# A change to a kernel

A Trainium2 kernel in Tile. Each change is traced through the code before it is run; then its result is given, and at the end why.

## The inputs

From the reference program:

~~~python
D_MODEL = 1024
BATCH = 1
SEQ = 2048
DEPTH = 1
CHUNK = 64
N_LEFT_CHUNKS = 8
A_HEADS = 8
A_HEAD_DIM = 64
A_WIDTH = A_HEADS * A_HEAD_DIM
REL_CLIP = 128
R_HEADS = 8
R_KEY_DIM = 64
R_VAL_DIM = 128
R_QK_WIDTH = R_HEADS * R_KEY_DIM
R_V_WIDTH = R_HEADS * R_VAL_DIM
ROPE_BASE = 10000.0
NORM_EPS = 1e-6
GN_EPS = 1e-5
NEG_INF = -1e30
IN_SPLITS = (A_WIDTH, A_WIDTH, A_WIDTH, A_WIDTH, R_QK_WIDTH, R_QK_WIDTH, R_V_WIDTH, R_V_WIDTH, D_MODEL, D_MODEL)
IN_WIDTH = 4 * A_WIDTH + 2 * R_QK_WIDTH + 2 * R_V_WIDTH + 2 * D_MODEL
kernel_name = "hybrid_chunk_attn_retention_gated"
_drawn_inputs = setup_inputs
def setup_inputs(seed: int = 0) -> dict:
    key = jax.random.key(seed)
    ks = jax.random.split(key, 10)
    x = jax.random.normal(ks[0], (BATCH, SEQ, D_MODEL), jnp.float32)
    norm_gain = 1.0 + 0.01 * jax.random.normal(ks[1], (DEPTH, D_MODEL), jnp.float32)
    w_in = jax.random.normal(ks[2], (DEPTH, D_MODEL, IN_WIDTH), jnp.float32) * D_MODEL ** -0.5
    rel_bias = 0.5 * jax.random.normal(ks[3], (DEPTH, A_HEADS, 2 * REL_CLIP + 1), jnp.float32)
    gn_gain = 1.0 + 0.01 * jax.random.normal(ks[4], (DEPTH, R_V_WIDTH), jnp.float32)
    w_out_attn = jax.random.normal(ks[5], (DEPTH, A_WIDTH, D_MODEL), jnp.float32) * A_WIDTH ** -0.5
    w_out_ret = jax.random.normal(ks[6], (DEPTH, R_V_WIDTH, D_MODEL), jnp.float32) * R_V_WIDTH ** -0.5
    w_out = jax.random.normal(ks[7], (DEPTH, D_MODEL, D_MODEL), jnp.float32) * D_MODEL ** -0.5
    final_gain = 1.0 + 0.01 * jax.random.normal(ks[8], (D_MODEL,), jnp.float32)
    return {"x": x, "norm_gain": norm_gain, "w_in": w_in, "rel_bias": rel_bias,
            "gn_gain": gn_gain, "w_out_attn": w_out_attn, "w_out_ret": w_out_ret,
            "w_out": w_out, "final_gain": final_gain}
def setup_inputs(seed=0):
    import zlib
    import numpy as np
    out = dict(_drawn_inputs(seed))
    spreads = {}
    factors = {'norm_gain': 7.951, 'rel_bias': 5.108, 'gn_gain': 8.0, 'final_gain': 5.996}
    for name, (base, spread) in spreads.items():
        noise = np.random.default_rng([zlib.crc32(name.encode()), seed]).standard_normal(out[name].shape)
        drawn = base * np.exp(spread * noise) if base else spread * noise
        out[name] = __import__('jax').numpy.asarray(drawn.astype(out[name].dtype))
    for name, factor in factors.items():
        out[name] = (out[name] * factor).astype(out[name].dtype)
    return out
~~~

## The kernel

This version passes the check below. Parts that the changes do not touch are left out, as marked.

~~~python
from collections import deque
from contextlib import ExitStack
import numpy as np
import concourse.bass as bass
import concourse.tile as tile
from concourse import mybir
from concourse._compat import with_exitstack
from concourse.masks import make_identity
F32 = mybir.dt.float32
F32R = mybir.dt.float32r
BF16 = mybir.dt.bfloat16
I32 = mybir.dt.int32
AF = mybir.ActivationFunctionType
ALU = mybir.AluOpType
AX = mybir.AxisListType
PSUM = bass.MemoryType.PSUM
DRAM = bass.MemoryType.DRAM
P = 128
SEQ = 2048
DM = 1024
CHUNK = 64
HEADS = 8
HD = 64
DV = 128
B = 512
NB = SEQ // B
T = 256
WIN = 640
ROPE_BASE = 10000.0
NORM_EPS = 1e-6
GN_EPS = 1e-5
MASK = 1e30
RSQRT_MAGIC = 1597463007.0
C_QA, C_KA, C_VA, C_GA = 0, 512, 1024, 1536
C_QR, C_KR, C_VR, C_GR = 2048, 2560, 3072, 4096
C_MA, C_MR = 5120, 6144
ORDERS = {"p": (0, 4, 1, 2, 3, 5, 6), "g": (0, 1, 3, 2, 4, 5, 6)}
ORDERS["h"] = (0, 5, 1, 2, 4, 3, 6)
ORDERS["f"] = LAST = (0, 3, 1, 2, 4, 5, 6)
ORDERS["s"], ORDERS["o"], ORDERS["l"] = (0, 4, 3, 1, 2, 5, 6), (0, 4, 1, 2, 3, 5, 6), (0, 4, 1, 2, 5, 6, 3)
AHEAD = 3
PARTS = 8
RAWS = 3
SUMS = 3
# ... lines 45 to 51 stand in the diff
ATT_FILLS = (1.0, 1.0)
PV_LAG = 3
RET_FILLS = (1.9, 2.2)
ROT_LATE = 10
PUT = 6
RAW_LEADS = (9, 8)
ROW_LEADS = (8, 7, 6, 5)
TR_LATER = 16
YR_0 = (2, 10, 1)
YR_1 = (102, 15, 2)
ONE = 31
@with_exitstack
def hybrid_kernel(
    ctx: ExitStack,
    tc: tile.TileContext,
    x: bass.AP,
    norm_gain: bass.AP,
    w_in: bass.AP,
    rel_rev: bass.AP,
    gn_gain: bass.AP,
    w_out_attn: bass.AP,
    w_out_ret: bass.AP,
    w_out: bass.AP,
    final_gain: bass.AP,
    rot_k: bass.AP,
    rot_q: bass.AP,
    dmask: bass.AP,
    kdecay: bass.AP,
    onehot: bass.AP,
    out: bass.AP,
):
    nc = tc.nc
    gammas = [1.0 - 2.0 ** (-5.0 - h) for h in range(HEADS)]
    const = ctx.enter_context(tc.tile_pool(name="const", bufs=1))
    res = ctx.enter_context(tc.tile_pool(name="res", bufs=1))
    wp = ctx.enter_context(tc.tile_pool(name="wp", bufs=1))
    small = ctx.enter_context(tc.tile_pool(name="small", bufs=4))
    ps_acc = ctx.enter_context(tc.tile_pool(name="ps_acc", bufs=4, space=PSUM))
    dram = ctx.enter_context(tc.tile_pool(name="dram", bufs=1, space=DRAM))
    phase = [None]
    epool, xpool = [None], [None]
    def r32(ap):
        return ap.bitcast(F32)
    def ACC(name):
        return ps_acc.tile([P, 512], F32, tag="acc", name=name)
    def C(name, dt=F32):
        return wp.tile([P, 512], dt, tag="c", bufs=CS, name=name)
    def E(name, dt=F32, shape=(P, 512)):
        return epool[0].tile(list(shape), dt, tag="e", name=name)
    def TR(name):
        return xpool[0].tile([P, 512], F32, tag="tr", name=name)
    def D(name, shape, dt=F32):
        return dram.tile(list(shape), dt, name=name)
    def open_phase(name, e_bufs, tr_bufs=0):
        st = ExitStack()
        phase[0] = st
        epool[0] = st.enter_context(tc.tile_pool(name=f"e_{name}", bufs=e_bufs, reuse_waits="tile"))
        if tr_bufs:
            xpool[0] = st.enter_context(
                tc.tile_pool(name=f"tr_{name}", bufs=tr_bufs, space=PSUM, reuse_waits="tile")
            )
        return st
    class Ordered:
        def __init__(self, engine):
            self.engine = engine
        def __getattr__(self, name):
            op = getattr(self.engine, name)
            def call(*a, **k):
                return tc.keep_in_program_order(op(*a, **k))
            return call
    strict = [True]
    class Sometimes(Ordered):
        def __getattr__(self, name):
            return super().__getattr__(name) if strict[0] else getattr(self.engine, name)
    pe, act, dve, pool = Ordered(nc.tensor), Sometimes(nc.scalar), Sometimes(nc.vector), Sometimes(nc.gpsimd)
    dma = Ordered(nc.sync).dma_start
    ident = const.tile([P, P], F32, name="ident")
    make_identity(nc, ident)
    gn = const.tile([P, HEADS], F32, name="gn")
    ng = const.tile([P, 8], F32, name="ng")
    NOH = 2 * ONE + 1
    ohr = const.tile([P, NOH], F32R, name="ohr")
    R = [
        [res.tile([P, 4, B], F32R, tag=f"r{m}{n}", name=f"r{m}{n}") for n in range(2)]
        for m in range(7)
    ]
    cscr = [D(f"cs_{m}", [4, P, B]) for m in range(7)]
    qascr = [[D(f"qas_{p}_{b}", [P, 2, 2, T], F32R) for b in range(NB)] for p in range(4)]
    kascr = [[D(f"kas_{h}_{b}", [P, B], F32R) for b in range(NB)] for h in range(HEADS)]
    vascr = [[D(f"vas_{h}_{b}", [P, B], F32R) for b in range(NB)] for h in range(HEADS)]
# ... lines 142 to 145 left out
    uascr = [[D(f"uas_{p}_{b}", [P, B]) for b in range(NB)] for p in range(4)]
    oascr = [[D(f"oas_{p}_{b}", [P, B]) for b in range(NB)] for p in range(4)]
    urscr = [[D(f"urs_{h}_{b}", [P, B]) for b in range(NB)] for h in range(HEADS)]
    orscr = [[D(f"ors_{p}_{b}", [2, P, B]) for b in range(NB)] for p in range(4)]
    yrscr = [D(f"yrs_{h}", [P, B]) for h in range(HEADS)]
    mascr = [[D(f"mas_{d}_{b}", [P, B]) for b in range(NB)] for d in range(8)]
    mrscr = [[D(f"mrs_{d}_{b}", [P, B]) for b in range(NB)] for d in range(8)]
    tascr = [[D(f"tas_{d}_{b}", [P, B]) for b in range(NB)] for d in range(8)]
    mxscr = [D(f"mxs_{b}", [8, P, B]) for b in range(NB)]
# ... lines 155 to 157 left out
    rsscr = [D(f"rss_{s}", [32, B]) for s in range(2)]
# ... lines 159 to 170 left out
        for _ in range(3):
# ... lines 172 to 189 left out
    def later(n, fn):
        order[0] += 1
        deferred.append((steps[0] + n, order[0], fn, free[0]))
        deferred.sort(key=lambda e: e[:2])
    def emit(at=0):
        _, _, fn, was = deferred.pop(at)
# ... lines 196 to 198 left out
    def put(lag, dst, src):
        later(lag, lambda: dma(dst, src))
    def soon(n, fn):
        later(n, fn) if ahead[0] else fn()
    def flush():
        while at := [n for n, e in enumerate(deferred) if not e[3]]:
            emit(at[0])
    class Chunk:
        def __init__(self, job, c):
            self.job, self.c = job, c
            self.raw, self.parts, self.b = None, {}, None
            self.ps, self.started, self.done, self.got = {}, set(), set(), {}
        def load(self, js=None):
            self.raw = self.raw or []
            for j in range(self.job.kh) if js is None else js:
                raw = wp.tile([P, 4, T], F32, tag="raw", bufs=RAWS, name=f"raw_{self.job.name}_{self.c}_{j}")
                (dma if self.job.resident else act.dma_start)(raw, self.job.stream(self.c, j))
                self.raw.append(raw)
        def half(self, j, c):
            if self.job.paired[self.c]:
                return self.raw[j].rearrange("p k (i h c) -> p k h i c", i=4, h=2)[:, :, c]
            return self.raw[j][:, :, c * P:(c + 1) * P]
        def shaped(self, t):
            return t.rearrange("p k (i c) -> p k i c", i=4) if self.job.paired[self.c] else t
        def make(self, key, src, eng):
            name = f"{self.job.name}_{self.c}_{key}"
# ... lines 225 to 228 left out
            self.parts[key] = ws
        def matmuls(self, o, ws, rs, start, stop):
            for k in range(4):
                mm = lambda a, b, first, last: pe.matmul(
                    o, a[:, k, :], b[:, k, :], start=first, stop=last, skip_group_check=True
# ... lines 234 to 245 left out
    SUM_AT = {
# ... lines 247 to 249 left out
        "first": {0: ("t1",), 3: ("t2",), 2: ("t3",), 5: ("t4",)},
# ... lines 251 to 257 left out
    class Strassen(Chunk):
# ... lines 259 to 261 left out
        def sum(self, dst, one, two, ring=None):
# ... lines 263 to 272 left out
        def before(self):
# ... lines 274 to 276 left out
            for k, q in enumerate(((1, 1), (1, 0), (0, 1), (0, 0)) if last else ((0, 0), (1, 1), (1, 0), (0, 1))):
                later(1 + 3 * k, lambda q=q: load(q))
        def sums(self, n):
            if self.b is None and len(self.raw or ()) == 2:
                self.b = {f"b{j + 1}{c + 1}": self.half(j, c) for j in range(2) for c in range(2)}
            for s in SUMS_OF:
                if s[0] in SUM_AT[self.job.orders[self.c] if strict[0] else "loose"].get(n, ()):
# ... lines 284 to 293 left out
        def product(self, n):
# ... lines 295 to 297 left out
            first = bank not in self.started
            self.started.add(bank)
            if self.c == len(job.chunks) - 1 and job.name == "out" and n == 3:
                yield from self.ending(o, self.parts.pop(n), R[m])
                return
            yield from self.matmuls(o, self.parts.pop(n), R[m], first, True)
# ... lines 304 to 332 left out
        def ending(self, o, ws, rs):
            os = o[:, 0:T], ACC("ps_out_end")[:, 0:T]
            for h in range(2):
                cs = slice(T * h, T * h + T)
                for k in range(4):
                    for n, (i, j) in enumerate(((0, 0), (0, 1), (1, 0))):
                        pe.matmul(
                            os[h], ws[i][:, k, :], rs[j][:, k, cs],
                            start=h == 1 and k + n == 0, stop=k == 3 and n == 2, skip_group_check=True,
# ... lines 342 to 356 left out
    class Rows(Strassen):
# ... lines 358 to 386 left out
        def prepare(self, at):
# ... lines 388 to 397 left out
            self.parts[at] = wh, wl
            *dsts, half = self.SUMS_AFTER.get(2 * ORDERS["g"].index(n) + kk, (0,))
            for dst in dsts:
                self.made(dst, half)
        def product(self, at):
            n, kk = at
            m, _, bank = PRODUCTS[n]
            wh, wl = self.parts.pop(at)
            for side in self.sides:
                o = side.bank(bank)
                first = bank not in side.started and kk == 0
                for k in range(2):
                    for t in range(2):
                        tok = slice((2 * side.a + t) * P, (2 * side.a + t + 1) * P)
                        rh, rl = (R[m][i][:, 2 * kk + k, tok] for i in range(2))
                        for q, (r, w) in enumerate(((rh, wh), (rh, wl), (rl, wh))):
                            pe.matmul(
                                o[:, t * T:(t + 1) * T], r, w[:, k, :],
                                start=first and k + t + q == 0, stop=kk == 1 and k + t + q == 4,
                                skip_group_check=True,
# ... lines 418 to 425 left out
    class Plain(Chunk):
        def at(self, n):
            kh = self.job.kh
            return n // (2 * kh), n // kh % 2, n % kh
        def prepare(self, n):
            c, i, j = self.at(n)
            if i == 0:
                self.make((c, j), self.half(j, c), dve)
        def product(self, n):
            job = self.job
            c, i, j = self.at(n)
            ws = self.parts[c, j] if i == 0 else self.parts.pop((c, j))
            o = self.bank((c, i))
            yield from self.matmuls(o, ws, R[job.resident[i, j]], j == 0, j == job.kh - 1)
            if j == job.kh - 1:
# ... lines 441 to 444 left out
    class Front(Chunk):
        def prepare(self, n):
# ... lines 447 to 450 left out
            ws = [R[m][part][:, slot, :].rearrange("p (k c) -> p k c", k=4) for part in range(2)]
# ... lines 452 to 454 left out
            self.parts[j, c] = ws
        def product(self, n):
            i, j, c = n
            o = self.bank((i, c))
            yield from self.matmuls(o, self.parts[j, c], R[((0, 1), (6, 2))[i][j]], j == 0, j == 1)
            if j:
                self.job.epilogue(self.c, i, c, o, True)
    class Job:
        def __init__(self, name, n, stream, epilogue, lo_pool=(), kh=2, resident=None, before=None, front=0, rows=()):
            self.name, self.kh, self.stream, self.epilogue = name, kh, stream, epilogue
            self.resident, self.lo_pool, self.before, self.front = resident, lo_pool, before, front
            self.paired = [False] * n
            self.when = 0 if not resident else 2 * (kh - 1)
            self.lead = 1 if not resident else kh
# ... lines 469 to 471 left out
            per = range(4 * kh) if resident else ORDERS[name[0]]
# ... lines 473 to 477 left out
            if name == "p1":
                self.orders[:2] = "first", "second"
# ... lines 480 to 505 left out
    def dense(jobs):
        chunks = [ch for job in jobs for ch in job.chunks]
        following = dict(zip(chunks, chunks[1:]))
        starts = [k for k, (job, ch, n) in enumerate(seq) if isinstance(ch, Plain) and ch.at(n)[2] == 0]
        count, begins = {}, {}
        for at, (job, ch, n) in enumerate(seq):
            if isinstance(ch, Strassen):
                begins.setdefault(ch, at)
        sooner = {at - lead: (ch, [j]) for ch, at in begins.items()
                  for j, lead in enumerate(ROW_LEADS if isinstance(ch, Rows) else RAW_LEADS)}
        one, two_, three = jobs[2].chunks[:3]
# ... lines 517 to 520 left out
        at = begins[one]
        sooner[at - 8], sooner[at - 5] = (one, [0]), (one, [1])
        first_out = jobs[-1].chunks[0]
        at = begins[first_out]
# ... lines 525 to 527 left out
        operands = {begins[ch] - 2: ch for ch in begins if ch.job.before}
        for at, (job, ch, n) in enumerate(seq):
            free[0] = job.name[0] == "g"
            count[ch] = count.get(ch, 0) + 1
# ... lines 532 to 546 left out
            for fn in hooks.get((job.name, ch.c, n), ()):
# ... lines 548 to 575 left out
    def start_up():
# ... lines 577 to 582 left out
        left, right = slice(0, P), slice(P, T)
# ... lines 584 to 586 left out
        def rows(xs, tok, t):
            for f in range(2):
                (act.dma_start if f and not tok else dma)(
                    xs[t][f], x[0, tok + t * P:tok + (t + 1) * P, 512 * f:512 * f + 512]
                )
        def quarter(c, key):
            j, h = int(key[1]) - 1, int(key[2]) - 1
            dma(ch[c].b[key], w_cols(w_in, jobs[0].cols[c], 2, j)[:, :, h * P:(h + 1) * P])
# ... lines 595 to 622 left out
        lower = epool[0].tile([P, 4, T], F32, tag="late", bufs=2, name="lower")
        ch[1].b.update({"b21": lower[:, :, left], "b22": lower[:, :, right]})
# ... lines 625 to 628 left out
        one = small.tile([P, 1], F32, tag="one", bufs=1, name="one")
# ... lines 630 to 634 left out
        rows(xb, B, 0)
        rows(xb, B, 1)
        for c in range(2):
            quarter(c, "b21")
            quarter(c, "b22")
            rows(xb, B, 2 + c)
# ... lines 641 to 739 left out
    def second_half(at):
        ss = small.tile([P, 8, 2], F32, tag="ss8", bufs=1, name="ss8")
        rs = small.tile([P, 8], F32, tag="rs8", bufs=1, name="rs8")
        def norm(t):
            xs = [E(f"xn_{t}_{f}") for f in range(2)]
            for f in range(2):
                dma(xs[f], x[0, 2 * B + t * P:2 * B + (t + 1) * P, 512 * f:512 * f + 512])
# ... lines 747 to 758 left out
        def piece(k):
            tiles = {}
            def fetch(i, f):
                a = tiles[i, f] = E(f"xs_{k}_{i}_{f}", shape=(P, 4, P))
                rows = x[0, (2 + i) * B:(3 + i) * B, 512 * f + k * P:512 * f + (k + 1) * P]
                dma(a, rows.rearrange("(t p) c -> p t c", p=P))
# ... lines 765 to 779 left out
            def first():
# ... lines 781 to 802 left out
            later(26, first)
# ... lines 804 to 807 left out
    def refill(m, k, src, lag):
        wh, wl = R[m][0][:, k, :], R[m][1][:, k, :]
        dma(r32(wl), src)
# ... lines 811 to 813 left out
        m, at = PRODUCTS[n][0], LAST.index(n)
# ... lines 815 to 826 left out
    def two(name, shape=(P, 512)):
# ... lines 828 to 839 left out
    def ep_ka(cc, b, j, src, ps):
        p = 2 * cc + j
        def go():
            kh, kl = two(f"ka_{b}_{p}")
            act.copy(kh, src)
            def rest():
                dve.tensor_tensor(kl, src, r32(kh), ALU.subtract)
                for i in range(2):
                    put(PUT, r32(kascr[2 * p + i][b][0:64, :]), r32(kh[64 * i:64 * i + 64, :]))
                    put(PUT, r32(kascr[2 * p + i][b][64:128, :]), r32(kl[64 * i:64 * i + 64, :]))
# ... lines 850 to 857 left out
    def ep_va(cc, b, j, src, ps, a):
        parts = src.rearrange("p (t q u d) -> p q u t d", t=2, q=2, u=2)
        vt = []
        def high(q):
            vt.append(E(f"vat_{b}_{a}_{j}_{q}", F32R, (P, 2, 2, P)))
            act.copy(vt[q][:, :, :, 0:HD], parts[:, q])
        def low(q):
            dve.tensor_tensor(vt[q][:, :, :, HD:P], parts[:, q], r32(vt[q][:, :, :, 0:HD]), ALU.subtract)
# ... lines 866 to 872 left out
    def load_tables(kind, cc, b):
        two_ = (rot_k[cc], kdecay[cc]) if kind == "k" else (rot_q[0, cc], rot_q[1, cc])
        tables[kind, cc, b] = [E(f"cs_{kind}_{cc}_{b}_{n}") for n in range(2)]
        for t, src in zip(tables[kind, cc, b], two_):
            dma(t, src[:, b * B:(b + 1) * B])
    firsts = {}
    def ep_rotated(kind):
        def epilogue(cc, b, j, src, ps):
# ... lines 881 to 884 left out
            j0, a0 = firsts.pop((kind, cc, b))
            xs = [a, a0] if j0 else [a0, a]
# ... lines 887 to 893 left out
            def both(n):
                dve.tensor_tensor(xs[n], xs[n], ts[n], ALU.add if n else ALU.subtract)
            late = 0 if b % 2 else ROT_LATE
            for n in range(2):
                later(late + 1 + n, lambda n=n: cross(n))
                later(late + 3 + 2 * n, lambda n=n: own(n))
                later(late + 4 + 2 * n, lambda n=n: both(n))
# ... lines 901 to 976 left out
    def projection(name, s, kinds, lo_pool=(), front=0):
        rows = [c for c, (col, _, _) in enumerate(kinds) if col in (C_VA, C_VR)]
        cols = [col + (2 * T if c in rows else T) * cc for c, (col, _, cc) in enumerate(kinds)]
        def epilogue(c, i, j, src, ps, *a):
            kinds[c][1](kinds[c][2], 2 * s + i, j, src, ps, *a)
        for c, (col, _, cc) in enumerate(kinds):
# ... lines 983 to 988 left out
        job.paired = [col in (C_KR, C_QR) for col, _, _ in kinds]
# ... lines 990 to 1003 left out
    def finish_yr(h, b, m, lead, hold=0):
        a, u, r = (E(f"{n}_{h}_{b}") for n in ("yr", "yv", "rb"))
        dma(a, orscr[h // 2][b][h % 2])
        dma(u, urscr[h][b])
        dma(r, rsscr[b // 2][8 * b + h].rearrange("(o d) -> o d", o=1).broadcast_to([P, B]))
# ... lines 1009 to 1016 left out
        at = max(lead + 5, hold - steps[0])
# ... lines 1018 to 1022 left out
    def before_ba(s):
        def load(c, i, j):
            d, b = 2 * c + j, 2 * s + i
            g = C(f"ga_{d}_{b}")
            dma(g, mascr[d][b])
# ... lines 1028 to 1034 left out
    def before_br(s):
        def load(c, i, j):
            d, b = 2 * c + j, 2 * s + i
            g, ta = C(f"gr_{d}_{b}"), C(f"ta_{d}_{b}")
            dma(g, mrscr[d][b])
            dma(ta, tascr[d][b])
# ... lines 1041 to 1050 left out
    def fill_wo(k):
        a = {}
        for i, j in ((0, 0), (1, 0), (1, 1), (0, 1)):
            a[i, j] = E(f"wo_{i}_{j}_{k}")
            row = (4 * j + k) * P
            dma(a[i, j], w_out[0, row:row + P, 512 * i:512 * i + 512])
# ... lines 1057 to 1064 left out
            dve.tensor_tensor(s2, s3, a[1, 1], ALU.add)
        def rest():
            dve.tensor_tensor(s4, a[0, 1], s2, ALU.subtract)
            place(1, a[0, 1])
            dve.tensor_tensor(a[1, 0], a[1, 0], a[1, 1], ALU.add)
            place(3, a[1, 0])
        later(10, sums)
        later(13, rest)
    def place_wo(m, first, every):
        for k in range(4):
            def low(k=k):
                dve.tensor_tensor(R[m][1][:, k, :], wo[m, k], r32(R[m][0][:, k, :]), ALU.subtract)
            later(first + every * k, lambda k=k: act.copy(R[m][0][:, k, :], wo[m, k]))
            later(first + every * k + 2, low)
    def mx_stream(c, j):
        b, u = c // 2, c % 2
        return mxscr[b][4 * j:4 * j + 4, :, T * u:T * u + T].rearrange("k p t -> p k t")
    rows_out, tiny = {}, []
    def before_out(c, i, j):
        t = 2 * c + j
        xr, fg = E(f"xr_{t}_{i}"), E(f"fg_{t}_{i}")
        dma(xr, x[0, t * P:(t + 1) * P, 512 * i:512 * i + 512])
        dma(
            fg, final_gain[512 * i:512 * i + 512].rearrange("(o d) -> o d", o=1).broadcast_to([P, 512]),
        )
        return xr, fg
    def ep_out(c, i, j, src, ps, half=None):
        t = 2 * c + j
        got = jobs[-1].chunks[c].got
        xr, fg = whole = got[i, j]
        if half is not None:
            xr, fg = (a[:, T * half:T * half + T] for a in whole)
        if c not in rows_out:
            rows_out[c] = ({}, small.tile([P, 2, 3], F32, tag="fs", bufs=3, name=f"fs_{c}"))
        tiles, fs = rows_out[c]
        last = c == SEQ // T - 1
        def added():
            dve.scalar_tensor_tensor(xr, src, 0.25, xr, ALU.mult, ALU.add)
            later(1, squares)
        def squares():
            junk = E(f"jk_{t}_{i}_{half or 0}", BF16)[:, 0:xr.shape[-1]]
            at = 2 if half == 0 else i
            act.activation(junk, xr, AF.Square, scale=DM ** -0.5, accum_out=fs[:, j, at:at + 1])
            pool.tensor_tensor(fg, xr, fg, ALU.mult)
            if half == 0:
                later(1, lambda: dve.tensor_tensor(fs[:, j, 1:2], fs[:, j, 1:2], fs[:, j, 2:3], ALU.add))
                return
            tiles[j, i] = whole[1]
            if len(tiles) == 4:
                finish()
        def finish():
            if not tiny:
                tiny.append(TR("tiny"))
            y = tiny[0][:, 0:2]
            r, tmp, v = (small.tile([P, 2], F32, tag=f"f{n}", bufs=2, name=f"f{n}_{c}") for n in "rtv")
            def first():
                dve.scalar_tensor_tensor(v, fs[:, :, 0], NORM_EPS, fs[:, :, 1], ALU.add, ALU.add)
                act.activation(tmp, v, AF.Sqrt)
            def scaled(j, f):
                a, w = tiles[j, f], r[:, j:j + 1]
                if last and not j:
                    dve.tensor_scalar(a, a, w, None, ALU.mult)
                elif last and f:
                    pool.tensor_scalar(a, a, w, 1.0, ALU.mult, ALU.mult)
                else:
                    act.mul(a, a, w)
                dst = out[0, (2 * c + j) * P:(2 * c + j + 1) * P, 512 * f:512 * f + 512]
                if last:
                    (act.dma_start if j else dma)(dst, a)
                else:
                    put(4, dst, a)
            later(3, first)
            later(5, lambda: refine(v, y, tmp, r))
            for k in range(4):
                later(7 + k, lambda k=k: scaled(k // 2, k % 2))
        added() if ps else later(1, added)
    def attention(s, sbp, ps_wide):
        ATT_FILL = ATT_FILLS[s]
        wide = ps_wide.tile([P, 1536], F32, tag="wide", name="wide")
        po = ps_wide.tile([P, 512], F32, tag="po", name="po")
# ... lines 1145 to 1154 stand in the diff
        def load_vs(h, b):
            if s and b == 2:
                load_v(h, 1)
            load_v(h, b)
        def load_q(h, b, un):
            q = E(f"qa_{h}_{b}_{un}", F32R, (P, 2, T))
            rows = qascr[h // 2][b][64 * (h % 2):64 * (h % 2) + 64, un]
            for half in range(2):
# ... lines 1163 to 1169 stand in the diff
            bt = sbp.tile([P, WIN], F32, tag="bt", bufs=2, name=f"bt_{h}")
            if s:
                near = bt[:, 384:640]
                dma(near, bandscr[h])
            else:
                near = E(f"near_{h}")[:, 0:256]
                dma(near, bass.AP(tensor=row.tensor, offset=row.offset, ap=[[1, P], [1, 256]]))
            bts[h] = bt, near
        def turn_bias(h):
            bt, near = bts[h]
            bts[h] = bt
            edge = near[:, 0:1] if s else near[:, 255:256]
            def far():
                for n in range(3):
                    act.copy(bt[:, P * n:P * n + P], edge.broadcast_to([P, P]))
            def close():
                if not s:
                    act.copy(bt[:, 384:640], near[:, ::-1])
                    pool.memset(bt[0:64, WIN - 64:WIN], MASK)
                    put(4, bandscr[h], bt[:, 384:640])
                pool.memset(bt[64:128, 0:64], MASK)
            later(1, close)
            later(0, far)
        def soft(h, b, t):
            un, a = divmod(t, 2)
            nm = f"{h}_{b}_{t}"
            if b > 0:
                s0, c0 = ((P, 384), (WIN + P, 256))[a]
                parts = [(0, c0), (c0, WIN)]
                w, k0 = WIN, t * P
            else:
                s0 = 1024 * a
                w, k0 = (t + 1) * P, B
                parts = [(0, w)]
# ... lines 1204 to 1215 stand in the diff
            def least():
                pair, at = (t, 0) if b > 0 else ((0, 0), (1, 0), (1, 2 * P), (0, P))[t]
                if (h, b, pair) not in wholes:
                    wholes[h, b, pair] = sbp.tile([P, WIN], F32, tag="pr", bufs=PR_BUFS, name=f"pr_{nm}")
                prs[h, b, t] = wholes[h, b, pair][:, at:at + w]
                dve.tensor_tensor_reduce(
                    prs[h, b, t], sp, bt[:, WIN - w:WIN], 1.0, 3.0e38, ALU.add, ALU.min, mn,
                )
            def exps():
                pr = prs[h, b, t]
                act.activation(pr[:, 0:w], pr[:, 0:w], AF.Exp, bias=mn, scale=-1.0, accum_out=rsum)
            def normed():
                pr = prs[h, b, t]
                dve.reciprocal(rsum, rsum)
                pool.tensor_scalar(pr[:, 0:w], pr[:, 0:w], rsum, 1.0, ALU.mult, ALU.mult)
            later(1, least)
            later(2, exps)
            later(4, normed)
        def weighted(h, b, gr):
            k0 = 0 if b > 0 else 4
            js = ((0, 1), (2,), (3,), (4,), (5,), (7, 6))[gr]
            tp = ACC(f"tp_{h}_{b}_{gr}")
            c, cut, parts = 0, [], []
            for j in js:
                ts = range(max(0, j - 4), min(4, j + 1))
                cut.append((j, c, ts))
                for t in ts:
                    at = (j - max(t, k0)) * P
                    pe.transpose(tp[:, c:c + P], prs[h, b, t][:, at:at + P], ident)
                    c += P
            def part(which):
                p = E(f"pt{which}_{h}_{b}_{gr}", F32R)
                parts.append(p)
                if which == "h":
                    act.copy(p[:, 0:c], tp[:, 0:c])
                else:
                    dve.tensor_tensor(p[:, 0:c], tp[:, 0:c], r32(parts[0][:, 0:c]), ALU.subtract)
            def product():
                for j, at, ts in cut:
                    n = len(ts) * P
                    v4 = vts[h, b - 1 + j // 4][:, j % 4, :]
                    for i, p in enumerate(parts):
                        pe.matmul(
                            po[:, ts[0] * P:ts[0] * P + n], v4, p[:, at:at + n],
                            start=j == (0 if b > 0 else 4) and i == 0, stop=gr == 5 and j == 6 and i == 1,
                            skip_group_check=True,
                        )
                if gr == 5:
                    later(1, out_)
            def out_():
                oa, u = E(f"oa_{h}_{b}")[0:64], uts[h, b]
                act.copy(oa, po[64:128])
                later(1, lambda: dve.tensor_tensor(oa, po[0:64], oa, ALU.add))
                later(3, lambda: pool.tensor_tensor(oa, oa, u, ALU.mult))
                put(6, oascr[h // 2][b][64 * (h % 2):64 * (h % 2) + 64], oa)
            part("h")
            later(1, lambda: part("l"))
            later(PV_LAG + (gr == 0), product)
        def plan(b):
            if b == 0:
                return 9, {2: 3, 4: 4, 6: 5}, {1: 0, 3: 1, 5: 2, 7: 3}
            return 12, {0: 0, 2: 1, 4: 2, 6: 3, 8: 4, 10: 5},                 {2: 0, 6: 1, 8: 2, 10: 3} if s else {2: 0, 4: 3, 6: 1, 8: 2}
        def slot(m, n, groups, softs):
            after = units[m + 1] if m + 1 < len(units) else None
            if n == 0 and after:
                h, b = after
                load_q(h, b, 1)
                if b == 2 * s and h + 1 < HEADS:
                    load_bias(h + 1)
                if b == 2 * s + 1 and h + 1 < HEADS:
                    turn_bias(h + 1)
# ... lines 1287 to 1300 stand in the diff
        fill(2)
        for m in range(-1, len(units)):
            length, *plans = plan(units[m][1] if m >= 0 else 2 * s + 1)
            for n in range(length):
                slot(m, n, *plans)
                if n == length - 2 and m + 2 < len(units):
# ... lines 1307 to 1312 stand in the diff
        RET_FILL = RET_FILLS[s]
        ssq = ps_ret.tile([32, 512], F32, tag="ssq", bufs=1, name="ssq")
        state = epool[0].tile([HD, 2, DV], F32, tag="state", bufs=1, name="state")
        sstks = {}
        todo = [(p, st) for p in range(4) for st in range(4 * s, 4 * s + 4)]
        tiles, values, dms = {}, {}, {}
        begun = [False]
        def load_scored(p, st):
            b, un = st // 2, st % 2
            nm = f"{p}_{st}"
            cc = p // 2
            ks = E(f"kr_{nm}", F32R, (P, 2, T))
            qs = []
            for n in range(2):
                dma(
                    r32(ks[64 * n:64 * n + 64]),
                    r32(krscr[cc][b][un, n, 2 * (p % 2):2 * (p % 2) + 2]).rearrange("i c h t -> (c h) i t"),
                )
            for i in range(2):
                q = E(f"qr_{nm}_{i}", F32R, (P, 2, T))
                for half in range(2):
                    dma(
                        r32(q[64 * half:64 * half + 64]),
                        r32(qrscr[cc][b][un, 2 * (p % 2) + i]).rearrange("c h n t -> (c h) n t"),
                    )
                qs.append(q)
            tiles[p, st] = ks, qs
        def load_valued(p, st):
            b, un = st // 2, st % 2
            nm = f"{p}_{st}"
            kd = E(f"kd_{nm}", F32R, (P, 2, T))
            dma(r32(kd), r32(kdscr[p][b][:, un]))
            vs = []
            for t in range(2):
                v = E(f"vr_{nm}_{t}", F32R, (P, 2, 2, DV))
                dma(r32(v), r32(vrscr[p][b][:, 2 * un + t]))
                vs.append(v)
            values[p, st] = vs, kd.rearrange("p i (t c) -> p i t c", t=2)
        def load_state(p, st):
            if st == 4:
                dma(state.rearrange("p i c -> p (i c)"), stscr[p])
                sstk = epool[0].tile([P, 2, DV], F32R, tag="sstk", bufs=2, name=f"sstk_{p}_{st}")
                dma(r32(sstk).rearrange("p i c -> p (i c)"), r32(skscr[p]))
                sstks[p, 4] = sstk
        def load_mask(p, i):
            dms.setdefault(p, []).append(E(f"dm_{p}_{i}")[:, 0:T + P])
            dma(dms[p][i], dmask[2 * p + i])
        def scores(p, st, i):
            nm = f"{p}_{st}_{i}"
            ks, qs = tiles[p, st]
            sp = ps_ret.tile([P, 512], F32, tag="sr", bufs=2, name=f"sr_{nm}")[:, 0:T + P]
            for kk in range(2):
                o = sp[:, kk * T:T + kk * P]
                kcol = ks[:, i, kk * P:(kk + 1) * P]
                pe.matmul(o, kcol, qs[i][:, 0, kk * P:], start=True, stop=False)
                pe.matmul(o, kcol, qs[i][:, 1, kk * P:], start=False, stop=True)
            got = []
            def masked():
                sm = E(f"sm_{nm}")[:, 0:T + P]
                dve.tensor_tensor(sm, sp, dms[p][i], ALU.mult)
                later(2, lambda: high(sm))
            def high(sm):
                got.append(E(f"sh_{nm}", F32R)[:, 0:T + P])
                act.copy(got[0], sm)
                later(2, lambda: low(sm))
            def low(sm):
                got.append(E(f"sl_{nm}", F32R)[:, 0:T + P])
                pool.tensor_tensor(got[1], sm, r32(got[0]), ALU.subtract)
            later(1, masked)
            return got
        def update(p, st):
            vs, kd = values[p, st]
            kv = ACC(f"kv_{p}_{st}")
            for i in range(2):
                for kk in range(2):
                    pe.matmul(
                        kv[:, i * 256:(i + 1) * 256], kd[:, i, kk, :], vs[kk][:, :, i, :],
                        start=(kk == 0), stop=(kk == 1),
                    )
            kvv = kv.rearrange("p (i c) -> p i c", i=2)
# ... lines 1393 to 1419 left out
        def output(p, st, i, parts, ops):
            qs, vs = tiles[p, st][1], values[p, st][0]
            o = ops[:, i * T:(i + 1) * T]
            sure(lambda: len(parts) == 2 and (st == 0 or (p, st) in sstks))
            sh, sl = parts
# ... lines 1425 to 1428 left out
            for kk in range(2):
                vh, vl = (vs[kk][:, n, i, :] for n in range(2))
                c = slice(kk * T, T + kk * P)
                ok = o[:, kk * P:]
                for n, (v, t) in enumerate(((vh, sh), (vh, sl), (vl, sh))):
                    pe.matmul(ok, v, t[:, c], start=(st == 0 and kk == 0 and n == 0), stop=(n == 2),
                              skip_group_check=bool(kk))
        def evacuate(p, st, ops):
# ... lines 1437 to 1458 left out
            def sums():
                sure(lambda: len(got) == 2)
                for i in range(2):
                    r = 8 * b + 2 * p + i
                    for n, t in enumerate(got):
                        pe.matmul(
                            ssq[:, un * T:(un + 1) * T], ohr[:, ONE - r:ONE - r + 32],
                            t[:, i * T:(i + 1) * T],
                            start=not begun[0], stop=(p == 3 and st == 4 * s + 3 and i == 1 and n == 1),
                            skip_group_check=True,
                        )
                        begun[0] = True
# ... lines 1471 to 1480 left out
        parts = {items[0]: scores(*items[0])}
        fill(RET_FILL)
        parts[items[1]] = scores(*items[1])
        fill(RET_FILL * 2)
        for n, (p, st, i) in enumerate(items):
# ... lines 1486 to 1496 left out
            output(p, st, i, parts.pop((p, st, i)), ops)
            if i == 1:
                pend = evacuate(p, st, ops)
            if n + 2 < len(items):
                parts[items[n + 2]] = scores(*items[n + 2])
# ... lines 1502 to 1514 left out
        for _ in range(3):
# ... lines 1516 to 1520 left out
        chain.append(lambda: dma(rsscr[s], y))
        for n, fn in enumerate(chain):
# ... lines 1523 to 1531 left out
    RYA = [{(0, 0): 0, (1, 0): 4}, {(0, 0): 5, (1, 0): 2}]
    RYR = [{(0, 0): 6, (0, 1): 1, (1, 0): 3, (1, 1): 0}, {(0, 0): 4, (0, 1): 5, (1, 0): 2, (1, 1): 6}]
    for s in range(2):
        jobs.append(Job(f"ba{s}", 4, w_stream(w_out_attn, [T * c for c in range(4)], 1), ep_ba(s),
                        kh=1, resident=RYA[s], before=before_ba(s)))
# ... lines 1537 to 1540 left out
    end, at = {}, 0
# ... lines 1542 to 1561 left out
    at = end["g0"] // 4
# ... lines 1563 to 1568 left out
    def tables_():
        oh = E("oh", shape=(P, NOH))
        ext = E("ext", shape=(HEADS, 257))
        row = E("row", shape=(HEADS, 511))
        dma(oh, onehot[:, 0:NOH])
        dma(ext, rel_rev)
        dma(gn, gn_gain.rearrange("o (k p) -> p (o k)", p=P))
# ... lines 1576 to 1584 left out
    def heads(s):
        st = open_phase(f"att{s}", E_ATT)
        with tc.tile_pool(name=f"sbp{s}", bufs=1, reuse_waits="tile") as sbp:
            with tc.tile_pool(name=f"ps_wide{s}", bufs=1, space=PSUM, reuse_waits="tile") as ps_wide:
                attention(s, sbp, ps_wide)
# ... lines 1590 to 1592 left out
        with tc.tile_pool(name=f"ps_ret{s}", bufs=1, space=PSUM, reuse_waits="tile") as ps_ret:
# ... lines 1594 to 1607 left out
    for key in ("b11", "b12", "b21", "b22"):
        ch.b[key] = E(f"{key}_p1", shape=(P, 4, P))
        j, h = int(key[1]) - 1, int(key[2]) - 1
        dma(ch.b[key], w_cols(w_in, jobs[2].cols[1], 2, j)[:, :, h * P:(h + 1) * P])
# ... lines 1612 to 1623 left out
    for s, (first, every, of) in enumerate((YR_0, YR_1)):
        for n, (i, h) in enumerate((i, h) for i in range(1 - s, 2) for h in range(HEADS)):
            hold = free_at + h % 4 if s and i and h > 3 else 0
            later(
                first + every * n // of,
# ... lines 1629 to 1633 left out
def _constants():
    half = HD // 2
    inv = np.power(np.float32(ROPE_BASE), -np.arange(half, dtype=np.float32) / np.float32(half))
# ... lines 1637 to 1643 left out
    gq, gk = (np.repeat(g.reshape(2, 4, 1, SEQ), half, axis=2).reshape(2, P, SEQ) for g in (gq, gk))
# ... lines 1645 to 1680 left out
~~~

## The check

Each version is built for the chip and then run in the instruction-level simulator with its race detector on. The run must end, and the outputs must be finite and agree with the reference within bounds. A version can fail by a data race, a semaphore race, a deadlock, NaN or inf, wrong values, a read of memory that it has not written, or a refusal by the build. The simulator fills memory that was never written with NaN and refuses most reads of bytes that still belong to an earlier tile. Tile gives a tile its slot at its first write; tiles of one tag take their slots in the order in which the code first writes them, while other ready work may be reordered; a deadlock over slots is found when the kernel is built. The race detector takes semaphore waits and drains, with what follows from them, as order. Queue order serves between TensorE's matmuls and transposes, except in the row-tile case below; on another engine it does not order a compute instruction's write after an earlier compute instruction's read, whatever the distance. It also counts as data races, when nothing orders them, two engines on one PSUM bank and 32-partition quadrant, reads included; two matmuls from different row tiles of one tiling mode into one bank and quadrant; and two Pool instructions in which different Q7 cores both read or both write the same 16 partitions, the cores being counted from each operand's start partition. A wait on an engine's compute instruction covers its earlier compute instructions. Most reads of SBUF or PSUM bytes last written under another tensor's name are refused, padding included.

## Change 1, to the kernel above

~~~diff
--- before.py
+++ after.py
@@ -45,7 +45,7 @@
 LO_LAG = 4
 CS = 6
 E_PROJ = 19
-E_ATT = 11
+E_ATT = 10
 E_RET = 22
 E_MRG = 23
 PR_BUFS = 5
@@ -1145,10 +1145,15 @@
         kts, vts, qts, bts, uts, oas, prs = {}, {}, {}, {}, {}, {}, {}
         units = [(h, b) for h in range(HEADS) for b in (2 * s, 2 * s + 1)]
         wholes = {}
+        both = sbp.tile([P, B], F32, tag="both", name="both")
         def load_k(h, b):
             kts[h, b] = sbp.tile([P, 2 * B], F32R, tag="kt", bufs=2, name=f"ka_{h}_{b}")
             for n in range(1 if b == 0 else 0, 2):
                 dma(r32(kts[h, b][:, n * B:n * B + B]), r32(kascr[h][b - 1 + n]))
+            if b == 1:
+                load_again(h, b)
+        def load_again(h, b):
+            dma(both[64:128], r32(kascr[h][b][0:64, :]))
         def load_v(h, b):
             vts[h, b] = E(f"va_{h}_{b}", F32R, (P, 4, P))
             dma(r32(vts[h, b]).rearrange("p t c -> p (t c)"), r32(vascr[h][b]))
@@ -1163,7 +1168,7 @@
                 dma(r32(q[64 * half:64 * half + 64]), r32(rows))
             qts[h, b, un] = q
         def load_u(h, b):
-            uts[h, b] = E(f"ua_{h}_{b}")[0:64]
+            uts[h, b] = both[0:64]
             dma(uts[h, b], uascr[h // 2][b][64 * (h % 2):64 * (h % 2) + 64])
         def load_bias(h):
             row = escr[h]
@@ -1204,12 +1209,26 @@
             sp = wide[:, s0:s0 + w]
             k = kts[h, b]
             q = qts[h, b, un]
-            for part in range(2):
+            qc = slice(a * P, (a + 1) * P)
+            def half(n, j0, j1, **k):
+                kh = (both.bitcast(F32R)[64:128, k0 + j0 - B:k0 + j1 - B] if n else kts[h, b][0:64, k0 + j0:k0 + j1])
+                pe.matmul(sp[:, j0:j1], q[64 * n:64 * n + 64, 1, qc], kh, skip_group_check=True, **k)
+            paired = b > 0 and (t or not s)
+            first = {0: (384, 512), 1: (256, 384)}.get(t) if paired else None
+            if first:
+                half(0, *first, start=True, stop=False)
+            for j0, j1 in parts:
+                begun = first and j0 <= first[0] < j1
+                pe.matmul(sp[:, j0:j1], q[:, 0, qc], k[:, k0 + j0:k0 + j1], start=not begun, stop=False,
+                          skip_group_check=True)
+            if paired:
+                lower, upper = (((0, 384), (512, 640)), ((0, 256), (384, 640)), ((0, 384), (384, 640)),
+                                ((0, 256), (256, 640)))[t]
+                for n, at in ((0, lower), (1, upper)) if t == 3 else ((1, upper), (0, lower)):
+                    half(n, *at, start=False, stop=True)
+            else:
                 for j0, j1 in parts:
-                    pe.matmul(
-                        sp[:, j0:j1], q[:, part, a * P:(a + 1) * P], k[:, k0 + j0:k0 + j1],
-                        start=(part == 0), stop=(part == 1),
-                    )
+                    half(0, j0, j1, start=False, stop=True)
             mn = small.tile([P, 1], F32, tag="mn", name=f"mn_{nm}")
             rsum = small.tile([P, 1], F32, tag="rsum", name=f"rsum_{nm}")
             bt = bts[h]
@@ -1287,14 +1306,16 @@
             if n == 6:
                 if m + 2 < len(units):
                     load_k(*units[m + 2])
-                if m >= 0:
-                    load_u(*units[m])
+            if n == 7 and m >= 0:
+                load_u(*units[m])
             if n in groups and m >= 0:
                 weighted(*units[m], groups[n])
             if n in softs and after:
                 soft(*after, softs[n])
         load_bias(0)
         load_k(*units[0])
+        if s:
+            load_again(*units[0])
         load_q(*units[0], 0)
         fill(12)
         turn_bias(0)
@@ -1307,6 +1328,8 @@
                     load_q(*units[m + 2], 0)
                 if n == length - 1 and m + 1 < len(units):
                     load_vs(*units[m + 1])
+                    if s and m + 2 < len(units):
+                        load_again(*units[m + 2])
                 fill(ATT_FILL if m >= 0 or n > 1 else 0)
         fill(PV_LAG + 3)
     def retention(s, ps_ret):
~~~

### Trace

**Step 1. The hunks.**
- Constants: `E_ATT = 11` becomes `10`, so tag "e" of the attention phases loses one 2 KiB slot.
- `both`, [128, 512] F32, one buffer in `sbp`. `load_k` calls `load_again` when `b == 1`. `load_again` fills `both[64:128]` from rows 0:64 of `kascr[h][b]`.
- `load_u`: `uts[h, b] = both[0:64]` replaces an E tile.
- `soft`: the second 128-row product becomes 64-row products from `half`, on `wide` banks 0 to 2.
- `slot`: `load_u` moves from n == 6 to n == 7.
- Start: `load_again(*units[0])` if `s`. Loop: `load_again(*units[m + 2])` at n == length - 1 if `s`.

**Step 2. Space.** E shrinks by 2048 bytes per partition. `both` adds 512 × 4 = 2048. The sum is unchanged.

**Step 3. What is computed?** `ep_ka` puts kh in rows 0:64 of `kascr` and kl in rows 64:128. `load_q` copies the same rows into both halves of `q`, so part 0 is qh twice and part 1 is ql twice. The old sum was qh·kh + qh·kl + ql·kh + ql·kl. The new one keeps the 128-row part 0 product and adds ql·kh over 64 rows. Only ql·kl is lost, a product of two rounding remainders and far below the kept terms. `Rows.product` drops the same kind of term with `(rh, wh), (rh, wl), (rl, wh)`.

**Step 4. Operands.** For n = 1, `q[64:128, 1, qc]` and `both.bitcast(F32R)[64:128, ...]` both start at partition 64. For n = 0, both start at 0. The output is 128 partitions from 0. The Trainium skill's TensorE page takes the row tile from where the operands start, at 0/32/64/96, so 64 is legal. The DMA writes F32 to F32, as for `kt`. The `**k` of `half` shadows `k`, but its body reads `kts[h, b]`, so nothing is mixed up.

**Step 5. Do the columns cover each window once, inside `both`?** Index into `both` is t·128 + j - 512.
- t=0: lower 0..384, `first` 384..512, upper 512..640; `both` 0..128.
- t=1: lower 0..256, `first` 256..384, upper 384..640; `both` 0..256.
- t=2: lower 0..384, upper 384..640; `both` 128..384.
- t=3: lower 0..256, upper 256..640; `both` 0+384-256=128..512.

Each window is covered exactly once and no index leaves 0..512. Unpaired cases (b = 0, or s = 1 with t = 0) run `half(0, j0, j1)` over all parts, from `kts[0:64]`.

**Step 6. Written bits.** For a = 0, `s0` = 128: sp 0..384 is bank 0 and 384..640 is bank 1. For a = 1, `s0` = 768: sp 0..256 is bank 1 and 256..640 is bank 2.
- t=0: `first` with start=True clears bank 1 and writes sp 384..512. Part (0,384) has `begun` false and starts bank 0. Part (384,640) has 384 <= 384 < 640, so start=False: it adds on 384..512, and overwrites 512..640 where bits are clear. Then upper and lower add.
- t=1: the same in bank 2; part (0,256) starts bank 1.
- t=2 and 3: `first` is None, `not None` is True, so both parts start.

The clear of bank 1 by t=1 falls after t=0 has issued all its sums, and bits are cleared, not data. Columns of `first` never see their own stop=True, but the page on PSUM gives `last_mm` no effect, and the group check is skipped.

**Step 7. Row tiles in one bank and quadrant?** The danger is a 64-row product at row 0 and one at row 64 in the same bank with nothing between.
- t=0: `first` is row 0, bank 1; upper is row 64, bank 1. Both 128-row parts are issued between, and the second of them writes bank 1. A 128-row matmul is no row tile of that mode, so queue order serves on each side. Then upper (bank 1) is beside lower (bank 0): different banks.
- t=1: `first` row 0 bank 2, 128-row parts, upper row 64 bank 2, lower row 0 bank 1.
- t=2: upper bank 1, lower bank 0. t=3: lower bank 1, upper bank 2.
- Between calls: t=0 ends with row 64 in bank 1, and t=1 opens with row 0 in bank 2. t=3 ends with row 64 in bank 2; the next unit is b=0 (s=0) or an unpaired t=0 (s=1), both of which open with 128-row matmuls.
- t=0 upper (bank 1) against t=1 lower (bank 1): the parts of t=1 lie between.

`pe` is `Ordered`, so the scheduler cannot remove these separators. A wait by VectorE on the last product covers the earlier ones.

**Step 8. Is `both[64:128]` the right block at each read?** In s=0 only b=1 units read it. `plan(0)` gives softs 1, 3, 5, 7 during slot m of (h,0), for (h,1). The load comes in `load_k(*units[m + 2])` at n == 6 of the slot before, where `after` is a b=0 unit that never reads `both`. First trip: m=-1, n=6 loads (0,1), read in m=0. In s=1, units[0] is loaded before the loop. In m=-1 its softs are at n = 2, 6, 8, 10, and n=11 loads units[1], after the last read. t=0 is unpaired, so the first read of new bytes is at n=6 of m=0. Middle trips repeat this, and the last is guarded by `m + 2 < len(units)`. The write after read across PE and DMA is a tracked dependency.

**Step 9. Does the shared `both[0:64]` get overwritten before the multiply of the previous unit is traced?** Group 5 at step S gives product S+3, `out_` S+4, and `pool.tensor_tensor(oa, oa, u, ALU.mult)` S+7. With `ATT_FILLS` at 1.0, each slot is about one step (the body of `fill` is left out). After a b=0 unit (n=6, length 9) that is n=4 of the next slot; after a 12-slot unit (n=10) it is n=5. `load_u` comes at n == 7, so even one step later it still follows. Every plan has n=7 (lengths 9 and 12). `uts` is needed at S+4, n=10 at the earliest, after n=7.

**Step 10. The last unit and the closing of `sbp`.** From n=10: two slot fills plus `fill(PV_LAG + 3)` = 6 make 8 steps. The multiply needs 7, so it is traced before the pool closes, with one step of room.

**Step 11. E slots, 10 now.** The removed tile lived from n=6 to about n=5 of the next slot, so it was absent only briefly. Near the old peak, n=3 in slot (h,1): four `pt`, two `va`, two `qa`, one `oa`, one `ua`, one `near` = 11, now 10. In its absent window (n=5, 6) one pair of `pt` has gone as well, so about 8 others remain. The start (m=-1) had no `ua`: q tiles, `near` and `va`. The epilogues of the filled jobs are left out, so this count cannot be completed; no printed line shows more than ten held at once.

**Step 12. Weighing.** No printed line gives a fault. The riskiest new access is the row-64 product into bank 1 (t=0) or bank 2 (t=1), after a row-0 product into the same bank. It is closed by the loop of 128-row matmuls between `half(0, *first, start=True, stop=False)` and `half(n, *at, start=False, stop=True)`. Next come the reuse of `both[0:64]`, closed by `if n == 7 and m >= 0`, and a slot deadlock with ten E slots through unseen epilogues. The forecast is a pass.

Verdict before the run: it passes the check (chance of passing: 77 in 100).

### Result

The version failed with a data race.

~~~text
PsumBankConflict: PSUM bank conflict (core 0): PE WRITE(wide_4214) and the earlier PE WRITE(wide_4214) both use PSUM bank 5, partitions 0-31, and nothing orders them: the earlier instruction is PE instruction #2009 and engine PE is only synchronized with PE instructions through #1993. PSUM collision: two Tensor Engine matmuls from different row tiles (stationary operands at SBUF partitions 0 and 64, tiling mode 64x128) write the same PSUM bank quadrant (partitions 0-127 and 0-127) without ordering. The PE array runs different row tiles of one tiling mode concurrently; on trn2 this is NRT error 1004 (PSUM_COLLISION) at 4 or more fp32 columns per matmul and silently wrong sums at 1-2 columns.
Prior Instruction I-4431 :  PE Matmult wait:S[DVE_49]>=461 out=[dt.float32@wide_4214_set+512:[[1536, 128], [1, 128]]] in=[dt.float32r@ka_0_1_4358_set+384:[[1024, 64], [1, 128]], dt.float32r@qa_0_1_0_4399_set+256:[[512, 64], [1, 128]]] start_tensor_calc=True stop_tensor_calc=False tile_size=(64, 128) tile_position=(0, 0) 
Current Instruction I-4434 :  PE Matmult wait:S[DMAHW5_49]>=624 out=[dt.float32@wide_4214_set+640:[[1536, 128], [1, 128]]] in=[dt.float32r@both_4216_set+32768:[[512, 64], [1, 128]], dt.float32r@qa_0_1_0_4399_set+33024:[[512, 64], [1, 128]]] start_tensor_calc=False stop_tensor_calc=True tile_size=(64, 128) tile_position=(64, 0) 
~~~

## Trying a fix

In `soft`, unit (0, 1), t=0, `s0` is 128. The earlier write, at wide+512, is `half(0, *first, ...)`: sp 384..512, operands at partition 0. The current one, at wide+640, is the upper product: sp 512..640, operands at partition 64. Both lie in columns 512..1023 of `wide`, one bank, both in mode 64x128. Step 7 trusted the 128-row products between them, but PE was synchronized only through #1993, before #2009: issuing is not ordering. At t=1 sp 256..384 and 384..640 repeat the slip at wide 1024..1407. A repair needs a semaphore wait or an explicit drain, or one row tile per bank within a call. `both` lacks the previous block, so the `first` columns cannot move to row 64; a 128-row product removes their row tile and keeps the pairing.

~~~diff
--- before.py
+++ after.py
@@ -1217,5 +1217,7 @@
             first = {0: (384, 512), 1: (256, 384)}.get(t) if paired else None
             if first:
-                half(0, *first, start=True, stop=False)
+                j0, j1 = first
+                pe.matmul(sp[:, j0:j1], q[:, 1, qc], k[:, k0 + j0:k0 + j1], start=True, stop=False,
+                          skip_group_check=True)
             for j0, j1 in parts:
                 begun = first and j0 <= first[0] < j1
~~~

In each paired call the row-0 and row-64 products now use different banks. Between calls, the `least` read of the shared bank should order them through VectorE. The new product reads loaded `kt` columns, starts the bank as before and merely restores ql·kl there. Space is unchanged. Remaining risks are a mixed-mode conflict, which the stated rule excludes, and a later fault around `both` that the early stop hid. A pass is likely. Chance of passing: 83 in 100.

The patched version passed the check.

The run reports no race and the values hold, with the two `first` blocks, t=0 and t=1, mended together and neither tested alone; the patched version was not run on a chip. It cures the fault: each paired call now keeps its row tiles in different banks, with no wait added. It gives up the 64-row product on those 128 columns, where ql·kl is computed again. No other place needs mending.

## Why change 1 failed

The check lets queue order serve between TensorE instructions, except across row tiles. Two row tiles of one mode that write one bank and quadrant need a wait or a drain between them, and a 128-row product queued in the middle is neither. The Trainium skill's page on PSUM likewise leaves that synchronization to software.

The old code of `soft` issued 128-row products only, so it had no row tiles there.

Chip harm is unclear: the message names error 1004, but full-array matmuls stand between the two row tiles here, and the run was in the simulator.

The trace in hindsight. Step 7 went wrong. It found the exact pair, "`first` is row 0, bank 1; upper is row 64, bank 1", and closed it with "A 128-row matmul is no row tile of that mode, so queue order serves on each side". That joined two queue-order links through an instruction in between, a rule stated neither by the check nor by the message. Listing bank and row tile of each `half` call, then looking for a wait between two that share a bank, would have shown it. The same false reason closed "t=0 upper (bank 1) against t=1 lower (bank 1)". What holds there is `least`: it waits for the products of t=0 and reads bank 1 on VectorE, and t=1 may write that bank only after it. That `least` is traced before the next call rests on `fill`, whose body is left out. Step 7 never lists t=1 lower against t=2 upper, or t=2 upper against t=3 lower, which share bank 1 too and are held in the same way. It closes t=3 against the next unit with "both of which open with 128-row matmuls", the same false reason. Step 7 also misread the order inside t=0: the loop runs `((1, upper), (0, lower))`, so t=0 ends with row 0 in bank 0, not with row 64 in bank 1. Step 12 named the right access as riskiest, but repeated that closure. The coverage of step 5 and the bit arithmetic of step 6 hold, and the patched version rests on both.

To carry over. When a matmul is split into 64-row products, list bank, quadrant and row tile for each write, and where two row tiles of one mode share a bank and quadrant, require a semaphore wait or a drain, or what follows from one, between them; a full-array matmul in the queue between them does not count as order for this check.
